# A change to a kernel

A Trainium2 kernel in Tile for eight cores. Each change is traced through the code before it is run; then its result is given, and at the end why.

## The inputs

From the reference program:

~~~python
D_MODEL = 1024
BATCH = 1
SEQ = 1024
DEPTH = 1
GRID_W = 64
D_MIX = 2 * D_MODEL
SSM_HEADS = 16
SSM_HEAD_DIM = 64
D_SSM = SSM_HEADS * SSM_HEAD_DIM
SSM_GROUPS = 2
HEADS_PER_GROUP = SSM_HEADS // SSM_GROUPS
D_STATE = 128
D_CONV = 5
CHUNK = 128
CONV_DIM = D_SSM + 2 * SSM_GROUPS * D_STATE
NA_HEADS = 16
NA_HEAD_DIM = 64
D_NA = NA_HEADS * NA_HEAD_DIM
NA_MAX_ROWS = 8
NA_COLS = 16
D_FF = 4 * D_MODEL
PROJ_DIM = D_SSM + CONV_DIM + 2 * SSM_HEADS + 3 * D_NA
EPS = 1e-5
kernel_name = "hymba_ssd_natten_sqrelu_block"
_drawn_inputs = setup_float32
def setup_float32(seed: int = 0) -> dict:
    key = jax.random.key(0)
    ks = jax.random.split(key, 20)
    f32 = jnp.float32
    L = DEPTH
    nrm = lambda k, shape, s: jax.random.normal(k, shape, f32) * s
    dt0 = jnp.exp(jax.random.uniform(ks[4], (L, 2, SSM_HEADS), f32, np.log(1e-3), np.log(1e-1)))
    dt_bias = dt0 + jnp.log(-jnp.expm1(-dt0))
    a_log = jnp.log(jax.random.uniform(ks[5], (L, 2, SSM_HEADS), f32, 1.0, 16.0))
    return {
        "x": jax.random.normal(ks[0], (BATCH, SEQ, D_MODEL), f32),
        "norm_mix_w": 1.0 + nrm(ks[1], (L, D_MODEL), 0.02),
        "w_in": nrm(ks[2], (L, D_MODEL, PROJ_DIM), D_MODEL ** -0.5),
        "conv_w": nrm(ks[3], (L, D_CONV, CONV_DIM), D_CONV ** -0.5),
        "conv_b": nrm(ks[6], (L, CONV_DIM), 0.02),
        "dt_bias_fwd": dt_bias[:, 0],
        "dt_bias_bwd": dt_bias[:, 1],
        "a_log_fwd": a_log[:, 0],
        "a_log_bwd": a_log[:, 1],
        "d_skip": 1.0 + nrm(ks[7], (L, SSM_HEADS), 0.02),
        "ssm_norm_w": 1.0 + nrm(ks[8], (L, D_SSM), 0.02),
        "q_norm_w": 1.0 + nrm(ks[9], (L, NA_HEAD_DIM), 0.02),
        "k_norm_w": 1.0 + nrm(ks[10], (L, NA_HEAD_DIM), 0.02),
        "rel_pos_bias": nrm(ks[11], (L, NA_HEADS, 2 * NA_MAX_ROWS - 1, 2 * NA_COLS - 1), 0.1),
        "w_out": nrm(ks[12], (L, D_MIX, D_MODEL), D_MIX ** -0.5),
        "norm_mlp_w": 1.0 + nrm(ks[13], (L, D_MODEL), 0.02),
        "w_mlp_in": nrm(ks[14], (L, D_MODEL, D_FF), D_MODEL ** -0.5),
        "w_mlp_out": nrm(ks[15], (L, D_FF, D_MODEL), D_FF ** -0.5),
    }
def setup_float32(seed=0):
    import zlib
    import numpy as np
    out = dict(_drawn_inputs(seed))
    spreads = {}
    factors = {'norm_mix_w': 2.885,
     'conv_b': 2.881,
     'd_skip': 8.0,
     'ssm_norm_w': 5.012,
     'q_norm_w': 8.0,
     'k_norm_w': 8.0,
     'rel_pos_bias': 6.867,
     'norm_mlp_w': 3.349}
    for name, (base, spread) in spreads.items():
        noise = np.random.default_rng([zlib.crc32(name.encode()), seed]).standard_normal(out[name].shape)
        drawn = base * np.exp(spread * noise) if base else spread * noise
        out[name] = __import__('jax').numpy.asarray(drawn.astype(out[name].dtype))
    for name, factor in factors.items():
        out[name] = (out[name] * factor).astype(out[name].dtype)
    return out
def setup_inputs():
    return {k: jnp.asarray(v).astype(jnp.bfloat16) for k, v in setup_float32(0).items()}
~~~

## The kernel

This version passes the check below.

~~~python
from concourse import mybir, bass
F32, BF, H16 = mybir.dt.float32, mybir.dt.bfloat16, mybir.dt.float16
AF = mybir.ActivationFunctionType
OP = mybir.AluOpType
AX = mybir.AxisListType
EPS = 1e-5
CORES = ("core_a", "core_b", "hbm")
def input_shard_spec():
    return {
        "rel_pos_bias": (None, CORES, None, None),
        "dt_bias_fwd": (None, CORES),
        "dt_bias_bwd": (None, CORES),
        "a_log_fwd": (None, CORES),
        "a_log_bwd": (None, CORES),
        "d_skip": (None, CORES),
    }
def kernel(tc, ins, outs):
    nc = tc.nc
    G = [list(range(8))]
    x_d, w_in_d = ins["x"], ins["w_in"]
    import contextlib
    es = contextlib.ExitStack()
    with es:
        es.enter_context(nc.allow_non_contiguous_dma(reason="column slices of weights"))
        P0 = es.enter_context(tc.tile_pool(name="p0", bufs=1, side="left"))
        DR = es.enter_context(tc.tile_pool(name="dram", bufs=1, space=bass.MemoryType.DRAM))
        PS = es.enter_context(tc.psum_pool(name="ps", bufs=1))
        def pst(shape, dtype=F32, tag="g", bufs=4):
            return PS.tile(shape, dtype, tag=tag, bufs=bufs, name=tag)
        es1 = contextlib.ExitStack()
        P1 = es1.enter_context(tc.tile_pool(name="p1", bufs=1, side="left"))
        es0 = contextlib.ExitStack()
        WO = es0.enter_context(tc.tile_pool(name="wo", bufs=1, side="right"))
        esn = contextlib.ExitStack()
        PN = esn.enter_context(tc.tile_pool(name="pn", bufs=1, side="right"))
        es2 = contextlib.ExitStack()
        P2 = es2.enter_context(tc.tile_pool(name="p2", bufs=1, side="right"))
        ET = mybir.EngineType
        mfront = contextlib.ExitStack()
        mfront.enter_context(tc.manual_schedule(engines={ET.PE, ET.Activation, ET.DVE, ET.Pool, ET.SP}))
        xt = [P1.tile([128, 1024], BF, tag="xt", bufs=8, name="xt") for t in range(8)]
        dq = nc.sync
        def load_x(t):
            dq.dma_start(out=xt[t][:], in_=x_d[0, t * 128:(t + 1) * 128, :])
        rowsA = P0.tile([24, 128], BF, name="rowsA")
        rowsB = P0.tile([32, 128], BF, name="rowsB")
        load_x(0)
        load_x(1)
        dq.dma_start(out=rowsA[0:8, :], in_=ins["norm_mix_w"][0].rearrange("(r d) -> r d", d=128))
        load_x(2)
        dq.dma_start(out=rowsA[8:16, :], in_=ins["norm_mlp_w"][0].rearrange("(r d) -> r d", d=128))
        load_x(3)
        dq.dma_start(out=rowsA[16:24, :], in_=ins["ssm_norm_w"][0].rearrange("(r d) -> r d", d=128))
        pid = nc.sync.partition_id()
        wseg = {}
        def load_w(s, base):
            n = 132 if s == "v" else 128
            w = P1.tile([128, 8, n], BF, name="w_" + s)
            dq.dma_start(out=w[:, :, 0:128],
                         in_=w_in_d[0, :, bass.ds(pid * 128 + base, 128)].rearrange("(k p) n -> p k n", p=128))
            wseg[s] = w
        load_w("xs", 1024)
        dq.dma_start(out=rowsB[0:1, :], in_=ins["conv_b"][0:1, bass.ds(pid * 128, 128)])
        dq.dma_start(out=rowsB[1:5, :], in_=ins["conv_b"][0, 1024:1536].rearrange("(s p) -> s p", p=128))
        dq.dma_start(out=rowsB[5:10, :], in_=ins["conv_w"][0, :, bass.ds(pid * 128, 128)])
        load_w("z", 0)
        for j in range(5):
            dq.dma_start(out=rowsB[10 + 4 * j:14 + 4 * j, :],
                         in_=ins["conv_w"][0, j, 1024:1536].rearrange("(s p) -> s p", p=128))
        for t in range(4, 8):
            load_x(t)
        for i, nm in enumerate(("q_norm_w", "k_norm_w")):
            dq.dma_start(out=rowsB[30 + i:31 + i, :].rearrange("o (r d) -> o r d", d=64),
                         in_=ins[nm][0:1, :].unsqueeze(1).to_broadcast([1, 2, 64]))
        wbc = P1.tile([128, 8, 544], BF, name="wbc")
        dq.dma_start(out=wbc[:], in_=w_in_d[0, :, 2048:2592].rearrange("(k p) n -> p k n", p=128))
        load_w("v", 4640)
        dtb = P0.tile([128, 4], BF, name="dtb")
        alog = P0.tile([128, 4], BF, name="alog")
        dsk = P0.tile([128, 1], BF, name="dsk")
        for d, nm in enumerate(("fwd", "bwd")):
            dq.dma_start(out=dtb[:, 2 * d:2 * d + 2], in_=ins["dt_bias_" + nm][0, :].partition_broadcast(128))
            dq.dma_start(out=alog[:, 2 * d:2 * d + 2], in_=ins["a_log_" + nm][0, :].partition_broadcast(128))
        load_w("q", 2592)
        load_w("k", 3616)
        for h in range(2):
            dq.dma_start(out=dsk[h * 64:h * 64 + 64, :], in_=ins["d_skip"][0, h:h + 1].partition_broadcast(64))
        wv = wseg["v"]
        wo = WO.tile([128, 16, 1024], BF, name="wo")
        for q in range(4):
            dq.dma_start(out=wo[:, 4 * q:4 * q + 4, :],
                         in_=ins["w_out"][0, 512 * q:512 * q + 512, :].rearrange("(k p) n -> p k n", p=128))
        xrow = P0.tile([128, 1024], BF, name="xrow")
        dq.dma_start(out=xrow[:], in_=x_d[0, bass.ds(pid * 128, 128), :])
        def const(cmp, cm, pat, name):
            t = P0.tile([128, 128], BF, name=name)
            nc.gpsimd.memset(t[:], 1.0)
            nc.gpsimd.affine_select(out=t[:], in_=t[:], pattern=[[pat, 128]], compare_op=cmp, fill=0.0,
                                    base=0, channel_multiplier=cm)
            return t
        identb = const(OP.is_equal, 1, -1, "identb")
        nhalf = P0.tile([128, 1], F32, name="nhalf")
        nc.vector.memset(nhalf[:], -0.5)
        identh = P0.tile([128, 128], H16, name="identh")
        nc.vector.tensor_copy(identh[:], identb[:])
        scr = DR.tile([1, 1088], BF, name="scr")
        zr = PN.tile([1, 1088], BF, name="zr")
        nc.vector.memset(zr[:], 0.0)
        hT = P1.tile([128, 8, 1028], H16, name="hT")
        nc.gpsimd.memset(hT[:, :, 0:2], 0.0)
        nc.gpsimd.memset(hT[:, :, 1026:1028], 0.0)
        gpid = nc.gpsimd.partition_id()
        nc.gpsimd.dma_start(out=zr[:, 64:994], in_=ins["rel_pos_bias"][0].rearrange("h a b -> (h a b)").unsqueeze(0))
        tri_le = const(OP.is_ge, -1, 1, "tri_le")
        tri_ge = const(OP.is_ge, 1, -1, "tri_ge")
        ones = P0.tile([128, 128], BF, name="ones")
        nc.vector.memset(ones[:], 1.0)
        bd = P0.tile([128, 128], BF, name="bd")
        nc.vector.memset(bd[:], 0.0)
        nc.vector.memset(bd[0:64, 0:64], 1.0)
        nc.vector.memset(bd[64:128, 64:128], 1.0)
        eps_t = P0.tile([128, 1], F32, name="eps_t")
        nc.vector.memset(eps_t[:], EPS)
        one_t = P0.tile([128, 1], F32, name="one_t")
        nc.vector.memset(one_t[:], 1.0)
        u = P2.tile([128, 1028], BF, name="u")
        nc.vector.memset(u[:, 0:2], 0.0)
        nc.vector.memset(u[:, 1026:1028], 0.0)
        ss = P1.tile([128, 8], F32, name="ss")
        rs = P1.tile([128, 8], F32, name="rs")
        hs = [P1.tile([128, 1024], H16, tag="h", bufs=4, name="h") for t in range(8)]
        def sumsq(t, eng):
            if eng == "a":
                junk = P1.tile([128, 1024], BF, tag="junka", bufs=1, name="junka")
                nc.scalar.activation(out=junk[:], in_=xt[t][:], func=AF.Square, accum_out=ss[:, t:t + 1])
            else:
                junk = P1.tile([128, 1024], BF, tag="junkv", bufs=1, name="junkv")
                nc.vector.tensor_tensor_reduce(out=junk[:], in0=xt[t][:], in1=xt[t][:], scale=1.0, scalar=0.0,
                                               op0=OP.mult, op1=OP.add, accum_out=ss[:, t:t + 1])
            nc.gpsimd.tensor_scalar(rs[:, t:t + 1], ss[:, t:t + 1], 1.0 / 1024, EPS, op0=OP.mult, op1=OP.add)
            nc.gpsimd.tensor_tensor(out=rs[:, t:t + 1], in0=rs[:, t:t + 1], in1=nhalf[:], op=OP.pow)
        def scale_h(t):
            nc.vector.tensor_scalar(hs[t][:], xt[t][:], rs[:, t:t + 1], None, op0=OP.mult)
        def transp(t, tps):
            tt = t % 4
            for k in range(8):
                nc.tensor.transpose(tps[k // 2][:, k % 2, tt * 128:tt * 128 + 128], hs[t][:, k * 128:k * 128 + 128], identh[:])
        def evac(half, tps):
            for k in range(8):
                dst = hT[:, k, 2 + half * 512:2 + half * 512 + 512]
                if k % 2 == 0:
                    nc.vector.tensor_scalar(dst, tps[k // 2][:, k % 2, :], pcA[:, k:k + 1], None, op0=OP.mult)
                else:
                    nc.scalar.activation(out=dst, in_=tps[k // 2][:, k % 2, :], func=AF.Copy, scale=pcA[:, k:k + 1])
        def proj(seg, half, tag="g", bufs=4):
            ps = pst([128, 512], tag=tag, bufs=bufs)
            for k in range(8):
                nc.tensor.matmul(ps[:], lhsT=wseg[seg][:, k, :], rhs=hT[:, k, 2 + half * 512:2 + half * 512 + 512],
                                 start=(k == 0), stop=(k == 7))
            return ps
        tps = [pst([128, 2, 512], H16) for _ in range(4)]
        sumsq(0, "a")
        sumsq(1, "v")
        scale_h(0)
        transp(0, tps)
        sumsq(2, "a")
        scale_h(1)
        transp(1, tps)
        sumsq(3, "v")
        pA = pst([128, 24], BF, tag="pt", bufs=1)
        nc.tensor.transpose(pA[:], rowsA[:], identb[0:24, 0:24])
        pcA = P0.tile([128, 24], F32, name="pcA")
        scale_h(2)
        nc.vector.tensor_copy(pcA[:], pA[:])
        transp(2, tps)
        scale_h(3)
        transp(3, tps)
        evac(0, tps)
        gt = const(OP.is_gt, 1, -1, "gt")
        lt = const(OP.is_gt, -1, 1, "lt")
        pB = pst([128, 32], BF, tag="pt", bufs=1)
        nc.tensor.transpose(pB[:], rowsB[:], identb[0:32, 0:32])
        pcB = P0.tile([128, 32], F32, name="pcB")
        nc.vector.tensor_copy(pcB[:], pB[:])
        xsp0 = proj("xs", 0, "s", 2)
        zp0 = proj("z", 0, "s", 2)
        nc.vector.tensor_copy(u[:, 2:514], xsp0[:])
        sz = P2.tile([128, 1024], BF, name="sz")
        nc.scalar.activation(out=sz[:, 0:512], in_=zp0[:], func=AF.Silu)
        diags = P2.tile([128, 25, 128], BF, name="diags")
        def mkdiag(js):
            for j in js:
                nc.vector.tensor_scalar(diags[:, j, :], identb[:], pcB[:, 5 + j:6 + j], None, op0=OP.mult)
        tps = [pst([128, 2, 512], H16) for _ in range(4)]
        sumsq(4, "a")
        mkdiag(range(0, 5))
        sumsq(5, "v")
        scale_h(4)
        transp(4, tps)
        sumsq(6, "a")
        scale_h(5)
        transp(5, tps)
        sumsq(7, "v")
        scale_h(6)
        transp(6, tps)
        scale_h(7)
        transp(7, tps)
        evac(1, tps)
        nc.gpsimd.dma_start(out=scr[:], in_=zr[:])
        for d in range(2):
            nc.gpsimd.tensor_copy(wv[:, :, 128 + 2 * d:130 + 2 * d], wbc[:, :, bass.ds(gpid * 2 + 512 + 16 * d, 2)])
        xsp1 = proj("xs", 1, "s", 2)
        nc.vector.tensor_copy(u[:, 514:1026], xsp1[:])
        zp1 = proj("z", 1, "s", 2)
        nc.scalar.activation(out=sz[:, 512:1024], in_=zp1[:], func=AF.Silu)
        ppid = nc.tensor.partition_id()
        ubc = P2.tile([128, 4, 132], BF, name="ubc")
        mkdiag(range(5, 15))
        for b2 in range(2):
            ps = pst([128, 2, 132])
            for b in range(2):
                s = 2 * b2 + b
                for k in range(8):
                    nc.tensor.matmul(ps[:, b, :], lhsT=wbc[:, k, s * 128:s * 128 + 128], rhs=hT[:, k, bass.ds(ppid * 128, 132)],
                                     start=(k == 0), stop=(k == 7))
            nc.vector.tensor_copy(ubc[:, 2 * b2:2 * b2 + 2, :], ps[:])
        mkdiag(range(15, 25))
        xsT = P2.tile([128, 1024], BF, name="xsT")
        for half in range(2):
            cp = pst([128, 512])
            for j in range(5):
                nc.tensor.matmul(cp[:], lhsT=diags[:, j, :], rhs=u[:, half * 512 + j:half * 512 + j + 512],
                                 start=(j == 0), stop=(j == 4))
            nc.scalar.activation(out=xsT[:, half * 512:half * 512 + 512], in_=cp[:], func=AF.Silu, bias=pcB[:, 0:1])
        bcs = P2.tile([128, 8, 2, 128], BF, name="bcs")
        bcr = P2.tile([128, 8, 2, 128], BF, name="bcr")
        cp = pst([128, 4, 128])
        for s in range(4):
            for j in range(5):
                nc.tensor.matmul(cp[:, s, :], lhsT=diags[:, 5 + 4 * j + s, :], rhs=ubc[:, s, j:j + 128],
                                 start=(j == 0), stop=(j == 4))
        for s in range(4):
            isC, g = s // 2, s % 2
            nc.scalar.activation(out=bcs[:, 4 * g:4 * g + 4, isC, :], in_=cp[:, s, :].unsqueeze(1).to_broadcast([128, 4, 128]),
                                 func=AF.Silu, bias=pcB[:, 1 + s:2 + s])
        Tr = P1.tile([128, 15, 64], BF, tag="junka", bufs=1, name="Tr")
        sa = scr[:]
        for h in range(2):
            src = bass.AP(sa.tensor, sa.offset + 64 + h * 465 + 15 - 63, [[1, 64], [31, 15], [1, 64]])
            nc.gpsimd.dma_start(out=Tr[h * 64:h * 64 + 64, :, :], in_=src)
        anti = P0.tile([128, 128], BF, name="anti")
        nc.gpsimd.memset(anti[:], 0.0)
        for bs in (-63, -191):
            nc.gpsimd.affine_select(out=anti[:], in_=anti[:], pattern=[[1, 128]], compare_op=OP.not_equal, fill=1.0,
                                    base=bs, channel_multiplier=1)
        qbd = PN.tile([128, 16, 128], H16, name="qbd")
        nc.gpsimd.memset(qbd[:], 0.0)
        V = PN.tile([128, 8, 128], BF, name="V")
        dtr = P2.tile([128, 4, 8], F32, name="dtr")
        for cp2 in range(4):
            ps = pst([128, 2, 132])
            for cc_ in range(2):
                c = cp2 * 2 + cc_
                for k in range(8):
                    nc.tensor.matmul(ps[:, cc_, :], lhsT=hT[:, k, 2 + c * 128:2 + c * 128 + 128], rhs=wv[:, k, :],
                                     start=(k == 0), stop=(k == 7))
            nc.vector.tensor_tensor(out=dtr[:, :, 2 * cp2:2 * cp2 + 2], in0=ps[:, :, 128:132].rearrange("p c j -> p j c"),
                                    in1=dtb[:].unsqueeze(2).to_broadcast([128, 4, 2]), op=OP.add)
            nc.vector.tensor_copy(V[:, 2 * cp2:2 * cp2 + 2, :], ps[:, :, 0:128])
        with tc.collective(replica_groups=G, shared_outs=[bcr[:]], sems=1) as cc:
            (sb_,) = cc.sems
            inc = cc.remote_dma_broadcast_einops(bcr[:], bcs[:], remote_sem=sb_, rearrange="R p S i f -> S p R i f")
            cc.wait_inc(sb_, inc, acquire=[bcr[:]])
        def small(name, dtype=F32, n=8):
            return P2.tile([128, 4, n], dtype, name=name)
        nz, e1, l1, dt_, ea = small("nz"), small("e1"), small("l1"), small("dt_"), P2.tile([128, 4], F32, name="ea")
        loga, dec, cd = small("loga", BF), small("dec"), small("cd")
        nc.scalar.activation(out=ea[:], in_=alog[:], func=AF.Exp)
        nc.vector.scalar_tensor_tensor(out=nz[:], in0=dtr[:], scalar=-1.0, in1=dtr[:], op0=OP.mult, op1=OP.min)
        nc.scalar.activation(out=e1[:], in_=nz[:], func=AF.Exp)
        nc.scalar.activation(out=l1[:], in_=e1[:], func=AF.Ln, bias=one_t[:])
        nc.vector.scalar_tensor_tensor(out=dt_[:], in0=dtr[:], scalar=0.0, in1=l1[:], op0=OP.max, op1=OP.add)
        nc.vector.scalar_tensor_tensor(out=loga[:], in0=dt_[:], scalar=-1.0,
                                       in1=ea[:].unsqueeze(2).to_broadcast([128, 4, 8]), op0=OP.mult, op1=OP.mult)
        Vo = PN.tile([128, 7, 128], BF, name="Vo")
        nc.gpsimd.dma_start(out=Vo[0:64, :, :], in_=V[64:128, 0:7, :])
        nc.gpsimd.dma_start(out=Vo[64:128, :, :], in_=V[0:64, 1:8, :])
        dskf = P0.tile([128, 1], F32, name="dskf")
        nc.vector.tensor_copy(dskf[:], dsk[:])
        dskd = P0.tile([128, 128], BF, name="dskd")
        nc.vector.tensor_scalar(dskd[:], identb[:], dskf[:], None, op0=OP.mult)
        qw8 = P0.tile([128, 1], F32, name="qw8")
        nc.vector.tensor_scalar(qw8[:], pcB[:, 30:31], 0.125, None, op0=OP.mult)
        T = PN.tile([128, 15, 64], BF, name="T")
        Trf = Tr[:].rearrange("p a b -> p (a b)")
        Tflat = T[:].rearrange("p a b -> p (a b)")
        def bias_table():
            for uu in range(2):
                tps = pst([128, 512], tag="s", bufs=2)
                nc.tensor.matmul(tps[:, 0:480], lhsT=anti[:], rhs=Trf[:, uu * 480:uu * 480 + 480], start=True, stop=True)
                nc.vector.tensor_copy(Tflat[:, uu * 480:uu * 480 + 480], tps[:, 0:480])
            for h in range(2):
                a = T[h * 64:h * 64 + 64, :, 0:48]
                nc.gpsimd.affine_select(out=a, in_=a, pattern=[[0, 15], [1, 48]], compare_op=OP.is_ge, fill=-1e30,
                                        base=8, channel_multiplier=-1)
                a = T[h * 64:h * 64 + 64, :, 16:64]
                nc.gpsimd.affine_select(out=a, in_=a, pattern=[[0, 15], [-1, 48]], compare_op=OP.is_ge, fill=-1e30,
                                        base=7 - 16, channel_multiplier=1)
        Tf = T[:].rearrange("p a b -> p (a b)")
        kT = PN.tile([128, 1024], H16, name="kT")
        def qk_norm(s, half, ps):
            sq = PN.tile([128, 512], BF, tag="sq", bufs=2, name="sq")
            nc.scalar.activation(out=sq[:], in_=ps[:], func=AF.Square)
            return sq
        def qk_fin(s, half, ps, sq):
            sps = pst([128, 512], tag="s", bufs=2)
            nc.tensor.matmul(sps[:], lhsT=bd[:], rhs=sq[:], start=True, stop=True)
            ln = PN.tile([128, 512], F32, tag="sb", bufs=2, name="ln")
            nc.scalar.activation(out=ln[:], in_=sps[:], func=AF.Ln, scale=1.0 / 64, bias=eps_t[:])
            nc.scalar.activation(out=ln[:], in_=ln[:], func=AF.Exp, scale=-0.5)
            if s == "k":
                nc.vector.scalar_tensor_tensor(out=kT[:, half * 512:half * 512 + 512], in0=ps[:], scalar=pcB[:, 31:32],
                                               in1=ln[:], op0=OP.mult, op1=OP.mult)
            else:
                for h in range(2):
                    r = slice(h * 64, h * 64 + 64)
                    nc.vector.scalar_tensor_tensor(
                        out=qbd[r, half * 8:half * 8 + 8, h * 64:h * 64 + 64],
                        in0=ps[r, :].rearrange("p (a b) -> p a b", b=64), scalar=qw8[r, :],
                        in1=ln[r, :].rearrange("p (a b) -> p a b", b=64), op0=OP.mult, op1=OP.mult)
        prev = None
        for s, half in (("k", 0), ("q", 0), ("k", 1), ("q", 1)):
            ps = proj(s, half)
            cur = (s, half, ps, qk_norm(s, half, ps))
            if prev:
                qk_fin(*prev)
            prev = cur
            if (s, half) == ("k", 1):
                bias_table()
        qk_fin(*prev)
        mfront.close()
        es1.close()
        W1B = es.enter_context(tc.tile_pool(name="w1b", bufs=1, side="left", reuse_waits="tile"))
        w1 = [W1B.tile([128, 4096], BF, name="w1_%d" % k) for k in range(8)]
        for k in range(8):
            nc.sync.dma_start(out=w1[k][:], in_=ins["w_mlp_in"][0, 128 * k:128 * k + 128, :])
        tok = {}
        for s in ("xs", "B"):
            tp = pst([128, 8, 128], BF)
            for c in range(8):
                src = xsT[:, c * 128:c * 128 + 128] if s == "xs" else bcr[:, c, 0, :]
                nc.tensor.transpose(tp[:, c, :], src, identb[:])
            o = P2.tile([128, 8, 128], BF, name="tok_" + s)
            nc.vector.tensor_copy(o[:], tp[:])
            tok[s] = o
        CB = [P2.tile([128, 8, 128], BF, name="CB%d" % d) for d in range(2)]
        for hf in range(2):
            ps = pst([128, 4, 128])
            for c4 in range(4):
                c = hf * 4 + c4
                nc.tensor.matmul(ps[:, c4, :], lhsT=bcr[:, c, 0, :], rhs=bcr[:, c, 1, :],
                                 start=True, stop=True)
            for d, tri in enumerate((tri_le, tri_ge)):
                nc.vector.tensor_tensor(out=CB[d][:, hf * 4:hf * 4 + 4, :], in0=ps[:],
                                        in1=tri[:].unsqueeze(1).to_broadcast([128, 4, 128]), op=OP.mult)
        ps = pst([128, 2, 4, 8])
        for d, m in enumerate((gt, lt)):
            nc.tensor.matmul(ps[:, 0, 2 * d:2 * d + 2, :], lhsT=m[:], rhs=loga[:, 2 * d:2 * d + 2, :], start=True, stop=True)
        nc.tensor.matmul(ps[:, 1, :, :], lhsT=ones[:], rhs=loga[:], start=True, stop=True)
        nc.scalar.activation(out=dec[:], in_=ps[:, 0, :, :], func=AF.Exp)
        nc.scalar.activation(out=cd[:], in_=ps[:, 1, :, :], func=AF.Exp)
        xdt = P2.tile([128, 8, 2, 128], BF, name="xdt")
        xdec = P2.tile([128, 8, 2, 128], BF, name="xdec")
        for d in range(2):
            for h in range(2):
                j = 2 * d + h
                o = xdt[:, :, d, h * 64:h * 64 + 64]
                nc.vector.tensor_tensor(out=o, in0=tok["xs"][:, :, h * 64:h * 64 + 64],
                                        in1=dt_[:, j, :].unsqueeze(2).to_broadcast([128, 8, 64]), op=OP.mult)
                nc.gpsimd.tensor_tensor(out=xdec[:, :, d, h * 64:h * 64 + 64], in0=o,
                                        in1=dec[:, j, :].unsqueeze(2).to_broadcast([128, 8, 64]), op=OP.mult)
        Hs = P2.tile([128, 8, 2, 128], BF, name="Hs")
        nc.vector.memset(Hs[:, 0, 0, :], 0.0)
        nc.vector.memset(Hs[:, 7, 1, :], 0.0)
        for d in range(2):
            order = list(range(8)) if d == 0 else list(range(7, -1, -1))
            for g4 in range(2):
                ps = pst([128, 4, 128])
                for n4 in range(4):
                    c = order[g4 * 4 + n4]
                    if g4 * 4 + n4 == 7:
                        continue
                    nc.tensor.matmul(ps[:, n4, :], lhsT=tok["B"][:, c, :], rhs=xdec[:, c, d, :], start=True, stop=True)
                for n4 in range(4):
                    idx = g4 * 4 + n4
                    if idx == 7:
                        continue
                    c, cn = order[idx], order[idx + 1]
                    for h in range(2):
                        hh = slice(h * 64, h * 64 + 64)
                        nc.vector.scalar_tensor_tensor(out=Hs[:, cn, d, hh], in0=Hs[:, c, d, hh],
                                                       scalar=cd[:, 2 * d + h, c:c + 1], in1=ps[:, n4, hh],
                                                       op0=OP.mult, op1=OP.add)
        M, Cs = [], []
        for j in range(4):
            d = j // 2
            tri, m = ((tri_le, gt), (tri_ge, lt))[d]
            R = P2.tile([128, 8, 128], BF, tag="R", bufs=2, name="R")
            nc.gpsimd.tensor_tensor(out=R[:], in0=loga[:, j, :].unsqueeze(2).to_broadcast([128, 8, 128]),
                                    in1=tri[:].unsqueeze(1).to_broadcast([128, 8, 128]), op=OP.mult)
            W = P2.tile([128, 8, 128], BF, tag="W", bufs=2, name="W")
            E = P2.tile([128, 8, 128], BF, tag="E", bufs=2, name="E")
            for hf in range(2):
                ps = pst([128, 4, 128])
                nc.tensor.matmul(ps[:], lhsT=m[:], rhs=R[:, hf * 4:hf * 4 + 4, :], start=True, stop=True)
                nc.scalar.activation(out=W[:, hf * 4:hf * 4 + 4, :], in_=ps[:], func=AF.Exp)
                ps = pst([128, 4, 128])
                nc.tensor.matmul(ps[:], lhsT=ones[:], rhs=R[:, hf * 4:hf * 4 + 4, :], start=True, stop=True)
                nc.scalar.activation(out=E[:, hf * 4:hf * 4 + 4, :], in_=ps[:], func=AF.Exp)
            Mj = P2.tile([128, 8, 128], BF, name="M%d" % j)
            Cj = P2.tile([128, 8, 128], BF, name="C%d" % j)
            nc.vector.tensor_tensor(out=Mj[:], in0=W[:], in1=CB[d][:], op=OP.mult)
            nc.vector.tensor_tensor(out=Cj[:], in0=E[:], in1=bcr[:, :, 1, :], op=OP.mult)
            M.append(Mj)
            Cs.append(Cj)
        s_ss = P0.tile([128, 8, 128], BF, name="s_ss")
        for hf in range(2):
            yp = pst([128, 4, 128])
            nc.tensor.matmul(yp[:], lhsT=dskd[:], rhs=xsT[:, hf * 512:hf * 512 + 512], start=True, stop=False,
                             skip_group_check=True)
            for h in range(2):
                hh = slice(h * 64, h * 64 + 64)
                for c4 in range(4):
                    c = hf * 4 + c4
                    for d in range(2):
                        nc.tensor.matmul(yp[hh, c4, :], lhsT=xdt[:, c, d, hh], rhs=M[2 * d + h][:, c, :],
                                         start=False, stop=False, skip_group_check=True)
                        nc.tensor.matmul(yp[hh, c4, :], lhsT=Hs[:, c, d, hh], rhs=Cs[2 * d + h][:, c, :],
                                         start=False, stop=(d == 1), skip_group_check=True)
            nc.vector.tensor_tensor(out=s_ss[:, hf * 4:hf * 4 + 4, :], in0=yp[:],
                                    in1=sz[:, hf * 512:hf * 512 + 512].rearrange("p (a b) -> p a b", b=128), op=OP.mult)
        es2.close()
        W2 = es.enter_context(tc.tile_pool(name="w2", bufs=1, side="left", reuse_waits="tile"))
        w2 = [W2.tile([128, 4, 1024], BF, name="w2_%d" % q) for q in range(8)]
        for q in range(8):
            nc.sync.dma_start(out=w2[q][:],
                              in_=ins["w_mlp_out"][0, 512 * q:512 * q + 512, :].rearrange("(k p) n -> p k n", p=128))
        for r in range(8):
            nc.gpsimd.tensor_scalar(wo[:, r, :], wo[:, r, :], pcA[:, 16 + r:17 + r], None, op0=OP.mult)
        s_na = P0.tile([128, 8, 128], BF, name="s_na")
        r_na = P0.tile([128, 8, 128], BF, name="r_na")
        r_ss = P0.tile([128, 8, 128], BF, name="r_ss")
        P3 = es.enter_context(tc.tile_pool(name="p3", bufs=1, side="left", reuse_waits="tile"))
        with tc.collective(replica_groups=G, shared_outs=[r_na[:], r_ss[:]], sems=2) as cc:
            s0, s1 = cc.sems
            i1 = cc.remote_dma_broadcast_einops(r_ss[:], s_ss[:], remote_sem=s1, rearrange="R p S f -> S p R f")
            cc.wait_inc(s1, i1, acquire=[r_ss[:]])
            sqs = P3.tile([128, 8, 128], BF, tag="sqs", bufs=1, name="sqs")
            nc.vector.tensor_tensor(out=sqs[:], in0=r_ss[:], in1=r_ss[:], op=OP.mult)
            gp = pst([128, 2, 128])
            for g in range(2):
                for r in range(4):
                    nc.tensor.matmul(gp[:, g, :], lhsT=ones[:], rhs=sqs[:, 4 * g + r, :], start=(r == 0), stop=(r == 3))
            gr = P3.tile([128, 2, 128], F32, name="gr")
            nc.scalar.activation(out=gr[:], in_=gp[:], func=AF.Ln, scale=1.0 / 512, bias=eps_t[:])
            grb = P3.tile([128, 2, 128], BF, name="grb")
            nc.scalar.activation(out=grb[:], in_=gr[:], func=AF.Exp, scale=-0.5)
            gn = P3.tile([128, 8, 128], BF, name="gn")
            for g in range(2):
                nc.vector.tensor_tensor(out=gn[:, 4 * g:4 * g + 4, :], in0=r_ss[:, 4 * g:4 * g + 4, :],
                                        in1=grb[:, g, :].unsqueeze(1).to_broadcast([128, 4, 128]), op=OP.mult)
            s_naf = s_na[:].rearrange("p a b -> p (a b)")
            for i4 in range(4):
                pv = pst([128, 4, 128], tag="pv", bufs=1)
                for ii in range(4):
                    i = i4 * 4 + ii
                    r0 = min(max(i - 4, 0), 8)
                    S = pst([128, 512], tag="s", bufs=2)
                    nc.tensor.matmul(S[:], lhsT=qbd[:, i, :], rhs=kT[:, r0 * 64:r0 * 64 + 512], start=True, stop=True)
                    off = (r0 - i + 7) * 64
                    sb = PN.tile([128, 512], F32, tag="sb", bufs=2, name="sb")
                    nm = PN.tile([128, 1], F32, tag="nm", bufs=4, name="nm")
                    nc.vector.tensor_tensor_reduce(out=sb[:], in0=S[:], in1=Tf[:, off:off + 512], scale=-1.0, scalar=3e38,
                                                   op0=OP.add, op1=OP.min, accum_out=nm[:])
                    pr = PN.tile([128, 512], H16, tag="pr", bufs=2, name="pr")
                    sm = PN.tile([128, 1], F32, tag="sm", bufs=4, name="sm")
                    nc.scalar.activation(out=pr[:], in_=sb[:], func=AF.Exp, scale=-1.0, bias=nm[:], accum_out=sm[:])
                    ri = PN.tile([128, 1], F32, tag="ri", bufs=4, name="ri")
                    nc.vector.reciprocal(ri[:], sm[:])
                    dg = PN.tile([128, 128], H16, tag="dg", bufs=2, name="dg")
                    nc.vector.tensor_scalar(dg[:], identh[:], ri[:], None, op0=OP.mult)
                    pt = pst([128, 4, 128], tag="pt", bufs=1)
                    for kk in range(4):
                        nc.tensor.matmul(pt[:, kk, :], lhsT=pr[:, kk * 128:kk * 128 + 128], rhs=dg[:], start=True, stop=True)
                    pts = PN.tile([128, 4, 128], H16, tag="pts", bufs=2, name="pts")
                    if i % 2 == 0:
                        nc.vector.tensor_copy(pts[:], pt[:])
                    else:
                        nc.scalar.copy(pts[:], pt[:])
                    for kk in range(4):
                        vt = V[:, r0 // 2 + kk, :] if r0 % 2 == 0 else Vo[:, r0 // 2 + kk, :]
                        nc.tensor.matmul(pv[:, ii, :], lhsT=vt, rhs=pts[:, kk, :], start=(kk == 0), stop=(kk == 3))
                for h in range(2):
                    r = slice(h * 64, h * 64 + 64)
                    nc.vector.tensor_copy(s_naf[r, i4 * 256:i4 * 256 + 256].rearrange("p (a b) -> p a b", b=64),
                                          pv[r, :, h * 64:h * 64 + 64])
            esn.close()
            i0 = cc.remote_dma_broadcast_einops(r_na[:], s_na[:], remote_sem=s0, rearrange="R p S f -> S p R f")
            cc.wait_inc(s0, i0, acquire=[r_na[:]])
            P3b = es.enter_context(tc.tile_pool(name="p3b", bufs=1, side="left", reuse_waits="tile"))
            x2 = P3b.tile([128, 1024], F32, name="x2")
            x2b = P3b.tile([128, 1024], BF, name="x2b")
            s2_ = P3b.tile([128, 2], F32, name="s2_")
            op_ = [pst([128, 512]) for _ in range(2)]
            for ch in range(2):
                for r in range(8):
                    nc.tensor.matmul(op_[ch][:], lhsT=gn[:, r, :], rhs=wo[:, r, ch * 512:ch * 512 + 512],
                                     start=(r == 0), stop=False)
            for ch in range(2):
                cs = slice(ch * 512, ch * 512 + 512)
                for r in range(8):
                    nc.tensor.matmul(op_[ch][:], lhsT=r_na[:, r, :], rhs=wo[:, 8 + r, cs], start=False, stop=(r == 7))
                nc.vector.tensor_tensor(out=x2b[:, cs], in0=op_[ch][:], in1=xrow[:, cs], op=OP.add)
                nc.vector.tensor_tensor(out=x2[:, cs], in0=op_[ch][:], in1=xrow[:, cs], op=OP.add)
                jk = P3b.tile([128, 512], BF, tag="sqs", bufs=1, name="jk")
                nc.scalar.activation(out=jk[:], in_=x2[:, cs], func=AF.Square, accum_out=s2_[:, ch:ch + 1])
            rs2 = P3b.tile([128, 1], F32, name="rs2")
            nc.vector.tensor_tensor(out=rs2[:], in0=s2_[:, 0:1], in1=s2_[:, 1:2], op=OP.add)
            nc.vector.tensor_scalar(rs2[:], rs2[:], 1.0 / 1024, EPS, op0=OP.mult, op1=OP.add)
            nc.vector.reciprocal(rs2[:], rs2[:])
            h2T = P3b.tile([128, 8, 128], BF, name="h2T")
            tp = pst([128, 8, 128], BF)
            for k in range(8):
                nc.tensor.transpose(tp[:, k, :], x2b[:, k * 128:k * 128 + 128], identb[:])
                if k % 2 == 0:
                    nc.vector.tensor_scalar(h2T[:, k, :], tp[:, k, :], pcA[:, 8 + k:9 + k], None, op0=OP.mult)
                else:
                    nc.scalar.activation(out=h2T[:, k, :], in_=tp[:, k, :], func=AF.Copy, scale=pcA[:, 8 + k:9 + k])
        es0.close()
        P4 = es.enter_context(tc.tile_pool(name="p4", bufs=1, side="right", reuse_waits="tile"))
        gat = [P4.tile([128, 8, n], BF, name="gat%d" % i) for i, n in enumerate((512, 256, 256))]
        uT = P4.tile([128, 32, 128], BF, name="uT")
        for m4 in range(8):
            ps = pst([128, 4, 128])
            for mm in range(4):
                m = m4 * 4 + mm
                for k in range(8):
                    nc.tensor.matmul(ps[:, mm, :], lhsT=w1[k][:, m * 128:m * 128 + 128], rhs=h2T[:, k, :],
                                     start=(k == 0), stop=(k == 7))
            rl = P4.tile([128, 4, 128], F32, tag="rl", bufs=2, name="rl")
            nc.scalar.activation(out=rl[:], in_=ps[:], func=AF.Relu)
            nc.vector.tensor_tensor(out=uT[:, m4 * 4:m4 * 4 + 4, :], in0=rl[:], in1=rl[:], op=OP.mult)
        pieces = ((0, 512), (512, 256), (768, 256))
        with tc.collective(replica_groups=G, shared_outs=[g[:] for g in gat], sems=3) as cc:
            for (c0, n), g, sem in zip(pieces, gat, cc.sems):
                cs = slice(c0, c0 + n)
                ps = pst([128, n])
                for m in range(32):
                    nc.tensor.matmul(ps[:], lhsT=uT[:, m, :], rhs=w2[m // 4][:, m % 4, cs], start=(m == 0), stop=(m == 31))
                ob = P4.tile([128, n], BF, name="ob%d" % c0)
                nc.vector.scalar_tensor_tensor(out=ob[:], in0=ps[:], scalar=rs2[:], in1=x2[:, cs],
                                               op0=OP.mult, op1=OP.add)
                inc = cc.remote_dma_broadcast_einops(g[:], ob[:], remote_sem=sem, repeat="R p f -> S p R f")
                cc.wait_inc(sem, inc, acquire=[g[:]])
                nc.sync.dma_start(out=outs[0][0].rearrange("(r p) d -> p r d", p=128)[:, :, cs], in_=g[:])
~~~

## The check

Each version is built for the chip and then run in the instruction-level simulator with its race detector on. The run must end, and the outputs must be finite and agree with the reference within bounds. A version can fail by a data race, a semaphore race, a deadlock, NaN or inf, wrong values, a read of memory that it has not written, or a refusal by the build. The simulator fills memory that was never written with NaN and refuses most reads of bytes that still belong to an earlier tile. Tile gives a tile its slot at its first write; tiles of one tag take their slots in the order in which the code first writes them, while other ready work may be reordered; a deadlock over slots is found when the kernel is built.

## Change 1, to the kernel above

~~~diff
--- before.py
+++ after.py
@@ -42,15 +42,12 @@
         dq = nc.sync
         def load_x(t):
             dq.dma_start(out=xt[t][:], in_=x_d[0, t * 128:(t + 1) * 128, :])
-        rowsA = P0.tile([24, 128], BF, name="rowsA")
+        rowsA = P0.tile([8, 128], BF, name="rowsA")
+        rowsC = P0.tile([16, 128], BF, name="rowsC")
         rowsB = P0.tile([32, 128], BF, name="rowsB")
-        load_x(0)
-        load_x(1)
+        for t in range(4):
+            load_x(t)
         dq.dma_start(out=rowsA[0:8, :], in_=ins["norm_mix_w"][0].rearrange("(r d) -> r d", d=128))
-        load_x(2)
-        dq.dma_start(out=rowsA[8:16, :], in_=ins["norm_mlp_w"][0].rearrange("(r d) -> r d", d=128))
-        load_x(3)
-        dq.dma_start(out=rowsA[16:24, :], in_=ins["ssm_norm_w"][0].rearrange("(r d) -> r d", d=128))
         pid = nc.sync.partition_id()
         wseg = {}
         def load_w(s, base):
@@ -60,31 +57,27 @@
                          in_=w_in_d[0, :, bass.ds(pid * 128 + base, 128)].rearrange("(k p) n -> p k n", p=128))
             wseg[s] = w
         load_w("xs", 1024)
+        for t in range(4, 8):
+            load_x(t)
+        dq.dma_start(out=rowsC[0:8, :], in_=ins["norm_mlp_w"][0].rearrange("(r d) -> r d", d=128))
+        dq.dma_start(out=rowsC[8:16, :], in_=ins["ssm_norm_w"][0].rearrange("(r d) -> r d", d=128))
+        load_w("z", 0)
         dq.dma_start(out=rowsB[0:1, :], in_=ins["conv_b"][0:1, bass.ds(pid * 128, 128)])
         dq.dma_start(out=rowsB[1:5, :], in_=ins["conv_b"][0, 1024:1536].rearrange("(s p) -> s p", p=128))
         dq.dma_start(out=rowsB[5:10, :], in_=ins["conv_w"][0, :, bass.ds(pid * 128, 128)])
-        load_w("z", 0)
-        for j in range(5):
-            dq.dma_start(out=rowsB[10 + 4 * j:14 + 4 * j, :],
-                         in_=ins["conv_w"][0, j, 1024:1536].rearrange("(s p) -> s p", p=128))
-        for t in range(4, 8):
-            load_x(t)
+        dq.dma_start(out=rowsB[10:30, :].rearrange("(j s) p -> j s p", s=4),
+                     in_=ins["conv_w"][0, :, 1024:1536].rearrange("j (s p) -> j s p", p=128))
+        wbc = P1.tile([128, 8, 544], BF, name="wbc")
+        dq.dma_start(out=wbc[:], in_=w_in_d[0, :, 2048:2592].rearrange("(k p) n -> p k n", p=128))
+        load_w("v", 4640)
         for i, nm in enumerate(("q_norm_w", "k_norm_w")):
             dq.dma_start(out=rowsB[30 + i:31 + i, :].rearrange("o (r d) -> o r d", d=64),
                          in_=ins[nm][0:1, :].unsqueeze(1).to_broadcast([1, 2, 64]))
-        wbc = P1.tile([128, 8, 544], BF, name="wbc")
-        dq.dma_start(out=wbc[:], in_=w_in_d[0, :, 2048:2592].rearrange("(k p) n -> p k n", p=128))
-        load_w("v", 4640)
+        load_w("k", 3616)
+        load_w("q", 2592)
         dtb = P0.tile([128, 4], BF, name="dtb")
         alog = P0.tile([128, 4], BF, name="alog")
         dsk = P0.tile([128, 1], BF, name="dsk")
-        for d, nm in enumerate(("fwd", "bwd")):
-            dq.dma_start(out=dtb[:, 2 * d:2 * d + 2], in_=ins["dt_bias_" + nm][0, :].partition_broadcast(128))
-            dq.dma_start(out=alog[:, 2 * d:2 * d + 2], in_=ins["a_log_" + nm][0, :].partition_broadcast(128))
-        load_w("q", 2592)
-        load_w("k", 3616)
-        for h in range(2):
-            dq.dma_start(out=dsk[h * 64:h * 64 + 64, :], in_=ins["d_skip"][0, h:h + 1].partition_broadcast(64))
         wv = wseg["v"]
         wo = WO.tile([128, 16, 1024], BF, name="wo")
         for q in range(4):
@@ -99,6 +92,7 @@
                                     base=0, channel_multiplier=cm)
             return t
         identb = const(OP.is_equal, 1, -1, "identb")
+        nc.scalar.preload_act_table_set("silu_and_others")
         nhalf = P0.tile([128, 1], F32, name="nhalf")
         nc.vector.memset(nhalf[:], -0.5)
         identh = P0.tile([128, 128], H16, name="identh")
@@ -167,45 +161,55 @@
         scale_h(1)
         transp(1, tps)
         sumsq(3, "v")
-        pA = pst([128, 24], BF, tag="pt", bufs=1)
-        nc.tensor.transpose(pA[:], rowsA[:], identb[0:24, 0:24])
+        pA = pst([128, 8], BF, tag="pt", bufs=1)
+        nc.tensor.transpose(pA[:], rowsA[0:8, :], identb[0:8, 0:8])
         pcA = P0.tile([128, 24], F32, name="pcA")
         scale_h(2)
-        nc.vector.tensor_copy(pcA[:], pA[:])
+        nc.vector.tensor_copy(pcA[:, 0:8], pA[:])
         transp(2, tps)
         scale_h(3)
         transp(3, tps)
         evac(0, tps)
         gt = const(OP.is_gt, 1, -1, "gt")
         lt = const(OP.is_gt, -1, 1, "lt")
-        pB = pst([128, 32], BF, tag="pt", bufs=1)
-        nc.tensor.transpose(pB[:], rowsB[:], identb[0:32, 0:32])
         pcB = P0.tile([128, 32], F32, name="pcB")
-        nc.vector.tensor_copy(pcB[:], pB[:])
-        xsp0 = proj("xs", 0, "s", 2)
-        zp0 = proj("z", 0, "s", 2)
-        nc.vector.tensor_copy(u[:, 2:514], xsp0[:])
-        sz = P2.tile([128, 1024], BF, name="sz")
-        nc.scalar.activation(out=sz[:, 0:512], in_=zp0[:], func=AF.Silu)
+        def param_cols():
+            pB = pst([128, 48], BF, tag="pt", bufs=1)
+            nc.tensor.transpose(pB[:, 0:32], rowsB[:], identb[0:32, 0:32])
+            nc.tensor.transpose(pB[:, 32:48], rowsC[:], identb[0:16, 0:16])
+            nc.vector.tensor_copy(pcB[:], pB[:, 0:32])
+            nc.vector.tensor_copy(pcA[:, 8:24], pB[:, 32:48])
         diags = P2.tile([128, 25, 128], BF, name="diags")
         def mkdiag(js):
             for j in js:
                 nc.vector.tensor_scalar(diags[:, j, :], identb[:], pcB[:, 5 + j:6 + j], None, op0=OP.mult)
+        for d, nm in enumerate(("fwd", "bwd")):
+            nc.gpsimd.dma_start(out=dtb[:, 2 * d:2 * d + 2], in_=ins["dt_bias_" + nm][0, :].partition_broadcast(128))
         tps = [pst([128, 2, 512], H16) for _ in range(4)]
         sumsq(4, "a")
-        mkdiag(range(0, 5))
         sumsq(5, "v")
+        xsp0 = proj("xs", 0, "s", 2)
+        sz = P2.tile([128, 1024], BF, name="sz")
         scale_h(4)
         transp(4, tps)
+        nc.vector.tensor_copy(u[:, 2:514], xsp0[:])
         sumsq(6, "a")
         scale_h(5)
         transp(5, tps)
         sumsq(7, "v")
         scale_h(6)
         transp(6, tps)
+        zp0 = proj("z", 0, "s", 2)
         scale_h(7)
         transp(7, tps)
         evac(1, tps)
+        nc.scalar.activation(out=sz[:, 0:512], in_=zp0[:], func=AF.Silu)
+        param_cols()
+        mkdiag(range(0, 5))
+        for d, nm in enumerate(("fwd", "bwd")):
+            nc.gpsimd.dma_start(out=alog[:, 2 * d:2 * d + 2], in_=ins["a_log_" + nm][0, :].partition_broadcast(128))
+        for h in range(2):
+            nc.gpsimd.dma_start(out=dsk[h * 64:h * 64 + 64, :], in_=ins["d_skip"][0, h:h + 1].partition_broadcast(64))
         nc.gpsimd.dma_start(out=scr[:], in_=zr[:])
         for d in range(2):
             nc.gpsimd.tensor_copy(wv[:, :, 128 + 2 * d:130 + 2 * d], wbc[:, :, bass.ds(gpid * 2 + 512 + 16 * d, 2)])
@@ -275,6 +279,7 @@
             return P2.tile([128, 4, n], dtype, name=name)
         nz, e1, l1, dt_, ea = small("nz"), small("e1"), small("l1"), small("dt_"), P2.tile([128, 4], F32, name="ea")
         loga, dec, cd = small("loga", BF), small("dec"), small("cd")
+        nc.scalar.preload_act_table_set("natural_log_exp_and_others")
         nc.scalar.activation(out=ea[:], in_=alog[:], func=AF.Exp)
         nc.vector.scalar_tensor_tensor(out=nz[:], in0=dtr[:], scalar=-1.0, in1=dtr[:], op0=OP.mult, op1=OP.min)
         nc.scalar.activation(out=e1[:], in_=nz[:], func=AF.Exp)
~~~

### Trace

1. Hunks, in order.
 (a) `rowsA` shrinks to [8,128]. A new `rowsC` [16,128] in P0 takes the norm_mlp and ssm_norm rows, and the x loads are reordered.
 (b) The SP load order changes. Five conv_w DMAs into `rowsB[10+4*j:14+4*j]` become one DMA with `rowsB[10:30, :].rearrange("(j s) p -> j s p", s=4)`. The k and q loads swap, and the SP loads of dtb, alog and dsk are removed.
 (c) `preload_act_table_set("silu_and_others")` is added.
 (d) pA becomes [128,8]. pB becomes [128,48] inside `param_cols()`. `xsp0`, `zp0`, `mkdiag(range(0, 5))` and the Silu move. dtb, alog and dsk are loaded from gpsimd.
 (e) A second table preload precedes the `ea` Exp.

2. Hunk (a): who writes each row before a read?
 `rowsA[0:8, :]` is filled by the norm_mix DMA, and `nc.tensor.transpose(pA[:], rowsA[0:8, :], identb[0:8, 0:8])` reads exactly that. The result is [128,8], copied to `pcA[:, 0:8]`.
 `evac` uses `pcA[:, k:k + 1]` for k = 0..7, all inside those columns.
 rowsC rows 0..7 and 8..15 are each filled by one DMA. They land in pcA columns 8..15 and 16..23, which are the columns that `8 + k` and `16 + r` read much later. The names and indices match.

3. Hunk (d), PSUM.
 Tag "pt" has one slot. pA is written, copied out, and then pB takes the slot. pB is 48 bf16 values, 96 bytes, within one bank.
 Do the two transposes into one bank disturb each other? The PSUM page of the Trainium skill says that a 2-byte transpose clears written-bits but not data, and writes two slots as one word. Columns 0..31 and 32..47 both start on word boundaries and have even counts. Nothing accumulates, so both survive.
 The banks remain g 4, s 2, pt 1 and pv 1, eight in all.

4. Hunk (d), slots and order under `manual_schedule`: can PE and DVE wait on each other?
 PE runs xs-proj(0), transp(4), transp(5), transp(6), z-proj(0), transp(7).
 DVE runs sumsq(5), scale_h(4), the u copy from xsp0, scale_h(5), sumsq(7), scale_h(6), scale_h(7), then evac(1).
 xs-proj(0) needs evac(0), which DVE and ACT issue earlier. scale_h(4) needs h slot 0, which transp(0) frees. The u copy needs xs-proj(0), which stands before transp(4) on PE. scale_h(7) needs transp(3), already earlier.
 zp0 takes the second "s" slot. xsp1 takes the first after the u copy, and zp1 the second after Silu(zp0). On ACT that Silu follows evac(1), whose PE inputs are all issued before it. param_cols then follows on both engines. No cycle is present.

5. Moved reads of pcB.
 `mkdiag(range(0, 5))` stands after `param_cols()`. The later mkdiags, the conv biases, qw8 and `pcB[:, 31:32]` follow it. pcB therefore has its writer first.
 The write of `pcA[:, 8:24]` does not overlap the columns that evac(1) reads.

6. Moved small loads.
 dtb is loaded by gpsimd before the second `tps` and is read at the `dtr` add. alog and dsk are loaded before the `ea` Exp and the `dskf` copy. Shapes are unchanged: [128,2] columns and 64-partition halves.
 These are plain copies without transpose, so gpsimd may issue them. Tile supplies the waits. The Pool instructions beside them, the `rs` arithmetic and the `scr` store, touch other buffers.

7. Table preloads.
 They write no tile. Square and Copy come between the first preload and the Silu. The ScalarE page says that cheap functions appear in every set, and that a load is placed before any activation that needs one. The Trainium skill does not name "silu_and_others", so whether the call accepts that name cannot be settled from the lines.

8. Hunk (b), the merged conv DMA.
 rowsB has 128 bf16 elements per partition row, 256 bytes. After the rearrange, the destination pattern counted in flat elements is [4*128, 5], [128, 4], [1, 128], starting at partition 10.
 Source side: conv_w row j has a stride of 1536, s has a stride of 128, and p is contiguous. The values wanted are `rowsB[10 + 4*j + s] = conv_w[j, 1024 + 128*s : ...]`.
 By flat arithmetic, j=0, s=1 goes to partition 11, j=2, s=3 to partition 21, and j=4, s=3 to partition 29. That is the same mapping as the removed loop.

9. Does the DMA address it that way?
 The middle dim steps one whole partition and is not the leading dim. The DMA page of the Trainium skill says that such an SBUF-side pattern builds and runs but mis-addresses. The partition comes from dim 0 only, and later steps run inside that partition's row.
 Under that rule j=0, s=0 writes partition 10, bytes 0..255 of its row. j=0, s=1 writes partition 10 at bytes 256..511, past the end of rowsB. j=0, s=3 writes bytes 768..1023. j=2 writes only partition 18 of the tile, and j=4 only partition 26.
 The rows correctly written are 10, 14, 18, 22 and 26. The exemption for a destination walked through a DGE shape register does not show in these lines.

10. Could the two sides be merged to a legal form?
 The source's j and s would not fuse, since 4*128 is not 1536. A split into five DMAs would restore the old form, but no printed line makes one.

11. Consequence.
 Under step 9, rows 11..13, 15..17, 19..21, 23..25 and 27..29 have no writer, because the removed loop was their only one. `nc.tensor.transpose(pB[:, 0:32], rowsB[:], identb[0:32, 0:32])` reads all 32 rows, so it meets never-written bytes. Those bytes would be NaN.
 The stray bytes also land in whatever follows rowsB in partitions 10, 14, 18, 22 and 26.

12. Remaining places.
 The q_norm and k_norm row loads still fill rows 30 and 31, and conv_b rows 0..4 and conv_w rows 5..9 are intact. The k and q loads still precede their projections, and wbc its readers. P0 grows by 256 bytes for rowsC, which is small.

13. Weighing.
 Slots, banks, cross-engine order and moved parameters close by steps 2 to 6. The one serious fault is the merged DMA of step 8. Under the addressing stated in the Trainium skill, fifteen rows stay unwritten on every schedule, and the first visible event is the rowsB transpose reading them. If the check resolves the pattern by flat partition arithmetic, the mapping is exact and the version passes, so real doubt remains. The forecast is a read of never-written memory at the pB transpose.

Verdict before the run: it reads memory that it has not written, or goes out of bounds (chance of passing: 42 in 100).

### Result

The version read memory that it had not written, or went out of bounds.

~~~text
concourse.bass_interp.WorkerFailure: Worker process crashed during simulation: 1 (exit code 1), 2 (exit code 1), 3 (exit code 1), 4 (exit code 1), 5 (exit code 1), 6 (exit code 1), 7 (exit code 1), 8 (exit code 1)
Worker 1 raised ValueError: rowsB_126: access pattern [[512, 5], [1, 512]] at element offset 1280, with 2-byte elements, spans bytes [0, 1024) of each partition, counted from the tensor's first byte there, but the tensor's bytes there are [0, 256). On trn2 a run past the end does not wrap into the next partition: it lands on whatever is allocated after the tensor in the same one. Keep the access inside the tensor, or allocate one tensor that covers the whole range
(The other workers' errors are in this exception's `raised`, and on stderr.)
~~~

## Trying a fix

Step 9 found this fault. The message's offset 1280 is partition 10 times 128 elements; (s p) folds into the run [1, 512], 1024 bytes against rowsB's 256, while [512, 5] steps four rows per j. One DMA per j, each with s leading, keeps partitions in dim 0.

~~~diff
--- before.py
+++ after.py
@@ -66,6 +66,7 @@
         dq.dma_start(out=rowsB[1:5, :], in_=ins["conv_b"][0, 1024:1536].rearrange("(s p) -> s p", p=128))
         dq.dma_start(out=rowsB[5:10, :], in_=ins["conv_w"][0, :, bass.ds(pid * 128, 128)])
-        dq.dma_start(out=rowsB[10:30, :].rearrange("(j s) p -> j s p", s=4),
-                     in_=ins["conv_w"][0, :, 1024:1536].rearrange("j (s p) -> j s p", p=128))
+        for j in range(5):
+            dq.dma_start(out=rowsB[10 + 4 * j:14 + 4 * j, :],
+                         in_=ins["conv_w"][0, j, 1024:1536].rearrange("(s p) -> s p", p=128))
         wbc = P1.tile([128, 8, 544], BF, name="wbc")
         dq.dma_start(out=wbc[:], in_=w_in_d[0, :, 2048:2592].rearrange("(k p) n -> p k n", p=128))
~~~

The five DMAs write partitions 10 to 29, four rows each, inside 256 bytes, so all 32 rows are filled before the pB transpose. No tile grows and the rest of the new order stays. The simulated run stopped at this access, so a later fault could still show: the two transposes sharing pB, the moved gpsimd loads or the table preloads. The build already accepted the preloads and the slots, which leaves modest doubt. Chance of passing: 88 in 100.

The patched version passed the check.

The pass confirms that the five loads cure the fault. With dim 0 over four partitions, each row gets its own 128 elements, with no added order. It gives up only the single merged DMA for the 20 conv_w rows. The table preloads, the shared `pB` and the moved gpsimd loads passed together and were not tested alone, and the patched version was not run on a chip. No second place needs mending.

## Why change 1 failed

The deciding rule is that a DMA takes an SBUF partition from dim 0 alone, and later dims run on inside that partition. The Trainium skill's page on DMA states it, and the check enforces it. Before the change, each destination `rowsB[10 + 4 * j:14 + 4 * j, :]` stepped partitions in dim 0 only.

On a chip the results would be wrong. By the DMA page the pattern builds and runs, and the data lands in unrelated bytes. Here 768 stray bytes would follow the tile's row in each of partitions 10, 14, 18, 22 and 26, and fifteen rows would keep stale contents (not run).

The trace in hindsight. The forecast was right about the kind of failure, though it left 42 in 100 for a pass. Step 9 decided it by applying the dim-0 rule.

Step 13, "the first visible event is the rowsB transpose reading them", is false, and so is its forecast of "a read of never-written memory at the pB transpose". The load itself is refused first, as an access past the tensor's bytes. The fifteen unwritten rows of step 11 are a true consequence that the run did not reach.

Step 13's doubt about "flat partition arithmetic" is settled: the check does not wrap into the next partition. Step 7 left the table-set name open; the patched version keeps both preload calls and passes.

To carry over. When several row loads are merged into one DMA, check the SBUF side's dims after the rearrange: if a non-leading dim steps a whole row, the run continues inside one partition, so compare its byte span with the tile's row.
